# A change to a kernel

A Trainium2 kernel in Tile. Each change is traced through the code before it is run; then its result is given, and at the end why.

## The inputs

From the reference program:

~~~python
D_MODEL = 2048
BATCH = 1
SEQ = 256
DEPTH = 1
RET_H = 4
RET_DK = 256
RET_DV = 256
RET_W = RET_H * RET_DK
HG_H = 8
HG_DK = 128
HG_DV = 128
HG_W = HG_H * HG_DK
CHUNK = 128
IN_SIZES = [RET_W] * 4 + [HG_W] * 4 + [D_MODEL] * 2
IN_COLS = sum(IN_SIZES)
D_FF = 5632
CONV_W = 3
ROPE_BASE = 10000.0
NORM_EPS = 1e-6
HEAD_EPS = 1e-5
kernel_name = "hybrid_retention_hgrn2_convffn_adaln"
_drawn_inputs = setup_inputs
def setup_inputs(seed: int = 0) -> dict:
    key = jax.random.key(seed)
    ks = jax.random.split(key, 20)
    f32 = jnp.float32
    L = DEPTH
    nrm = lambda k, shape, scale: jax.random.normal(k, shape, f32) * scale
    x = nrm(ks[0], (BATCH, SEQ, D_MODEL), 1.0)
    c = nrm(ks[1], (BATCH, D_MODEL), 1.0)
    offset = jax.random.randint(ks[2], (BATCH, 1), 0, 1024, dtype=jnp.int32)
    positions = offset + jnp.arange(SEQ, dtype=jnp.int32)[None, :]
    return {
        "x": x,
        "c": c,
        "positions": positions,
        "w_ada": nrm(ks[3], (L, D_MODEL, 6 * D_MODEL), D_MODEL ** -0.5),
        "b_ada": nrm(ks[4], (L, 6 * D_MODEL), 0.01),
        "g_norm1": 1.0 + nrm(ks[5], (L, D_MODEL), 0.01),
        "w_in": nrm(ks[6], (L, D_MODEL, IN_COLS), D_MODEL ** -0.5),
        "w_ret_o": nrm(ks[7], (L, RET_H * RET_DV, D_MODEL), (RET_H * RET_DV) ** -0.5),
        "w_hg_o": nrm(ks[8], (L, HG_H * HG_DV, D_MODEL), (HG_H * HG_DV) ** -0.5),
        "w_out": nrm(ks[9], (L, D_MODEL, D_MODEL), D_MODEL ** -0.5),
        "hg_lb": nrm(ks[10], (L + 1, HG_W), 1.0),
        "g_norm2": 1.0 + nrm(ks[11], (L, D_MODEL), 0.01),
        "w_up": nrm(ks[12], (L, D_MODEL, 2 * D_FF), D_MODEL ** -0.5),
        "conv_w": nrm(ks[13], (L, CONV_W, 2 * D_FF), CONV_W ** -0.5),
        "conv_b": nrm(ks[14], (L, 2 * D_FF), 0.01),
        "w_down": nrm(ks[15], (L, D_FF, D_MODEL), D_FF ** -0.5),
        "g_final": 1.0 + nrm(ks[16], (D_MODEL,), 0.01),
    }
def setup_inputs(seed=0):
    import zlib
    import numpy as np
    out = dict(_drawn_inputs(seed))
    spreads = {}
    factors = {'b_ada': 3.334,
     'g_norm1': 8.0,
     'hg_lb': 3.11,
     'g_norm2': 8.0,
     'conv_b': 8.0,
     'g_final': 5.79}
    for name, (base, spread) in spreads.items():
        noise = np.random.default_rng([zlib.crc32(name.encode()), seed]).standard_normal(out[name].shape)
        drawn = base * np.exp(spread * noise) if base else spread * noise
        out[name] = __import__('jax').numpy.asarray(drawn.astype(out[name].dtype))
    for name, factor in factors.items():
        out[name] = (out[name] * factor).astype(out[name].dtype)
    return out
~~~

## The kernel

This version passes the check below. Parts that the changes do not touch are left out, as marked.

~~~python
import math
from collections import deque
from contextlib import ExitStack
import numpy as np
import concourse.bass as bass
import concourse.tile as tile
from concourse import mybir
from concourse._compat import with_exitstack
from concourse.masks import make_identity
F32 = mybir.dt.float32
F32R = mybir.dt.float32r
I32 = mybir.dt.int32
AF = mybir.ActivationFunctionType
ALU = mybir.AluOpType
P = 128
D = 2048
T = 256
NT = T // P
KT = D // P
RH, RD = 4, 256
HH, HD = 8, 128
W1 = 1024
FF = 5632
FT = FF // P
G = 512
NORM_EPS = 1e-6
# ... lines 27 to 35 stand in the diff
    a = np.float32(6.28125)
    b = np.float32(round((TWO_PI - float(a)) * 2**18) / 2**18)
    c = np.float32(TWO_PI - float(a) - float(b))
    return float(a), float(b), float(c)
class Kernel:
    def __init__(self, ctx, tc, a):
        self.tc, self.nc, self.a = tc, tc.nc, a
        self.consts = ctx.enter_context(tc.tile_pool(name="consts", bufs=1))
        self.wp = ctx.enter_context(tc.tile_pool(name="wp", bufs=1))
        self.sb = ctx.enter_context(tc.tile_pool(name="sb", bufs=1))
        self.ps = ctx.enter_context(tc.tile_pool(name="ps", bufs=1, space=bass.MemoryType.PSUM))
        self.back = deque()
        self.credit = 0.0
        self.n = 0
    def blk(self, shape, dtype=F32, name="b"):
        self.n += 1
        return self.sb.tile(shape, dtype, name=f"{name}_{self.n}", tag="k4", bufs=25)
    def s2(self, shape, dtype=F32, name="m"):
        self.n += 1
        return self.sb.tile(shape, dtype, name=f"{name}_{self.n}", tag="k2", bufs=5)
    def s1(self, shape, dtype=F32, name="h"):
        self.n += 1
        return self.sb.tile(shape, dtype, name=f"{name}_{self.n}", tag="k1", bufs=8)
    def small(self, shape, dtype=F32, name="s", bufs=4):
        self.n += 1
        return self.sb.tile(shape, dtype, name=f"{name}_{self.n}", tag=name, bufs=bufs)
    def pg(self):
        self.n += 1
        return self.ps.tile([P, G], F32, name=f"pg_{self.n}", tag="pg", bufs=4)
# ... lines 65 to 89 stand in the diff
        nc = self.nc
        w = raw.shape[2]
        self.n += 1
        wh = self.wp.tile([P, m, w], F32R, name=f"wh_{self.n}", tag="wh", bufs=4)
        wl = self.wp.tile([P, m, w], F32R, name=f"wl_{self.n}", tag="wl", bufs=4)
        nc.scalar.activation(wh, raw[:, i : i + m, :], AF.Copy)
# ... lines 96 to 129 stand in the diff
    def constants(self):
        nc, a, c = self.nc, self.a, self.consts
        self.ident = c.tile([P, P], F32, name="ident")
        make_identity(nc, self.ident)
        self.ones = c.tile([P, P], F32, name="ones")
        nc.vector.memset(self.ones, 1.0)
        self.eps1 = c.tile([P, 1], F32, name="eps1")
# ... lines 137 to 139 left out
        self.halfpi = c.tile([P, 1], F32, name="halfpi")
        nc.vector.memset(self.halfpi, math.pi / 2)
        self.sc = c.tile([P, KT], F32, name="sc")
        nc.scalar.dma_start(out=self.sc, in_=a["cT"])
        nc.scalar.activation(self.sc, self.sc, AF.Silu)
    def small_loads(self):
        nc, a, c = self.nc, self.a, self.consts
        def ld(name, shape, dt=F32):
            t = c.tile(shape, dt, name=name)
            nc.gpsimd.dma_start(out=t, in_=a[name])
            return t
# ... lines 151 to 158 stand in the diff
        self.decay = ld("decay", [P, RH, 3 * P])
        self.convw = ld("convw", [P, 4, 2 * FT])
    def rstd(self, ss, n, eps, cols, name="rs"):
        nc = self.nc
        r = self.small([P, cols], name=name)
        nc.scalar.activation(r, ss, AF.Sqrt, bias=eps, scale=1.0 / n)
# ... lines 165 to 210 stand in the diff
                for j in range(2 * m):
                    nc.tensor.matmul(ps[j][:, 0:1], lhsT=raw[:, i, j * P : (j + 1) * P], rhs=self.sc[:, k + i : k + i + 1], start=k + i == 0, stop=k + i == KT - 1)
        return [p[:, 0:1] for p in ps]
    def gemv(self, name, w):
# ... lines 215 to 221 stand in the diff
            raw = self.load(src[:, k : k + n, :], n, w)
            for i in range(n):
                s = self.sc[:, k + i : k + i + 1]
                if k + i == 0:
                    nc.vector.tensor_scalar(acc, raw[:, i, :], s, None, ALU.mult)
                else:
                    nc.vector.scalar_tensor_tensor(acc, raw[:, i, :], s, acc, ALU.mult, ALU.add)
            k += n
            yield n * (w * 1.05e-3 + 0.07)
        self.acc = acc
    def columns(self, acc, w):
# ... lines 233 to 287 stand in the diff
        self.lb1 = c.tile([P, HH], F32, name="lb1")
        m = self.small([P, HH], name="lbm", bufs=1)
        e = self.small([P, 2, HH], name="lbe", bufs=1)
        nc.vector.tensor_tensor(m, self.lbT[:, 0, :], self.lbT[:, 1, :], ALU.max)
        for i in range(2):
            nc.vector.tensor_tensor(e[:, i, :], self.lbT[:, i, :], m, ALU.subtract)
        nc.scalar.activation(e, e, AF.Exp)
        nc.vector.tensor_tensor(m, e[:, 0, :], e[:, 1, :], ALU.add)
        nc.vector.reciprocal(m, m)
        nc.vector.tensor_tensor(self.lb, e[:, 0, :], m, ALU.mult)
        nc.vector.tensor_scalar(self.lb1, self.lb, -1.0, 1.0, ALU.mult, ALU.add)
        yield 1.0
    def to_T(self, src, b):
        ps = self.po()
        for j in range(2):
            for t in range(NT):
                self.nc.tensor.transpose(ps[:, (2 * j + t) * P : (2 * j + t + 1) * P], src[:, t, (b + j) * P : (b + j + 1) * P], self.ident)
        return ps.rearrange("p (j t) -> p j t", j=2)
# ... lines 306 to 314 stand in the diff
        yield 0.8
        l0 = self.blk([P, 4, T], name="l0")
        l1 = self.blk([P, 4, T], name="l1")
        nc.vector.tensor_scalar(l0, f, 2.0**-62, None, ALU.max)
# ... lines 319 to 327 left out
        b = l1
        for h in range(4):
            for c in range(2):
                x = slice(c * P, (c + 1) * P)
# ... lines 332 to 340 stand in the diff
        qe = self.s2([P, 4, P], name="qe")
        nc.scalar.activation(qe, b[:, :, P:], AF.Exp)
        nc.vector.tensor_tensor(qe, qe, q[:, :, P:], ALU.mult)
        nc.vector.tensor_tensor(ke, b[:, :, P - 1 : P].to_broadcast([P, 4, P]), b[:, :, :P], ALU.subtract)
# ... lines 345 to 347 left out
        ps = self.po()
# ... lines 349 to 358 left out
        kt = self.blk([P, 4, T], name="kt")
        nc.gpsimd.memset(kt, 0.0)
        for lev, n in enumerate(LEVELS):
# ... lines 362 to 380 left out
            dst = at.rearrange("p h (c b u n) -> p (h c) b u n", c=2, u=2, n=n)[:, :, :, 1, :]
# ... lines 382 to 385 left out
        for t in range(NT):
            ps = self.po()
            for h in range(4):
                cols = slice(h * P, (h + 1) * P)
# ... lines 390 to 392 left out
            ss = self.small([P, 4], name="ssh")
            sq = self.s2([P, P], name="sqh")
            for h in range(4):
                nc.scalar.activation(sq, ps[:, h * P : (h + 1) * P], AF.Square, accum_out=ss[:, h : h + 1])
            r = self.rstd(ss, HD, self.eps2, 4, name="rsh")
            nc.vector.tensor_tensor(o[:, t, :].rearrange("p (h d) -> p h d", h=4), ps.rearrange("p (h d) -> p h d", h=4), r[:, :, None].to_broadcast([P, 4, P]), ALU.mult)
            yield 0.8
# ... lines 400 to 425 stand in the diff
            for u in range(2):
                nc.tensor.matmul(ps[:, :T], lhsT=kT[:, 2 * h + u, :P], rhs=qT[:, 2 * h + u, :], start=u == 0, stop=u == 1)
            for u in range(2):
                nc.tensor.matmul(ps[:, T : 3 * P], lhsT=kT[:, 2 * h + u, P:], rhs=qT[:, 2 * h + u, P:], start=u == 0, stop=u == 1)
# ... lines 430 to 432 left out
        for t in range(NT):
# ... lines 434 to 436 left out
            for h in range(2):
                cols = slice(h * RD, (h + 1) * RD)
# ... lines 439 to 449 left out
            for h in range(2):
                cols = slice(h * RD, (h + 1) * RD)
                nc.scalar.activation(o[:, t, cols], ps[:, cols], AF.Identity, bias=nb[:, h : h + 1], scale=r[:, h : h + 1])
            yield 1.2
        self.orr[hb] = o
# ... lines 455 to 460 stand in the diff
            ps = self.to_T(o, b)
# ... lines 462 to 479 stand in the diff
                if hT[k // 2] is None:
                    hT[k // 2] = self.blk([P, 2, 2 * T], F32R, name="hT")
# ... lines 482 to 614 stand in the diff
        for step in self.pieces(self.a["wup"][i], KT):
            for kt, wh, wl in step:
                act = h2T[kt // 2][:, kt % 2, :]
                for j in range(4):
# ... lines 619 to 625 stand in the diff
            y = self.s1([P, T], name="uy")
            u = self.s1([P, T], name="u")
            nc.scalar.activation(y, ps[j][:, T:], AF.Copy)
            nc.vector.tensor_tensor(y, y, ps[j][:, :T], ALU.add)
# ... lines 630 to 632 left out
            nc.vector.scalar_tensor_tensor(u[:, 2:], y[:, : T - 2], w[0], u[:, 2:], ALU.mult, ALU.add)
            if j < 2:
                nc.scalar.activation(u, u, AF.Silu)
            us.append(u)
# ... lines 637 to 662 stand in the diff
def _pack(w):
    k, n = w.shape
    return np.ascontiguousarray(w.reshape(k // P, P, n).transpose(1, 0, 2))
def _groups(w, starts):
    return np.stack([_pack(w[:, s : s + G]) for s in starts])
def _tables():
    t = np.arange(P)
    lmask = np.zeros((P, len(LEVELS), 64), np.int32)
    for i, n in enumerate(LEVELS):
        cols = t.reshape(-1, 2, n)[:, 1, :].reshape(-1)
# ... lines 673 to 678 left out
    full = np.where(diff >= 0, np.exp(np.maximum(diff, 0)[None] * log_g[:, None, None]), 0.0) * RD**-0.5
    decay = np.concatenate([full[:, :P, :], full[:, P:, P:]], axis=2).transpose(1, 0, 2)
    freq = np.float32(10000.0) ** (-np.arange(0, RD, 2, dtype=np.float32) / np.float32(RD))
    return {
# ... lines 683 to 710 stand in the diff
    for ci, m in enumerate(CHUNKS):
        rows = slice(k0 * P, (k0 + m) * P)
        out[f"wa{ci}"] = _groups(win[rows], ATT)
        k = k0
        for u, n in enumerate(ADA_UNITS[ci]):
            s = slice(k * P, (k + n) * P)
# ... lines 717 to 728 stand in the diff
    import concourse.bacc as bacc
    nc = bacc.Bacc("TRN2", target_bir_lowering=False, num_devices=1)
# ... lines 731 to 737 stand in the diff
def kernel(**inputs):
    from concourse.bass_utils import run_bass_kernel_spmd
# ... lines 740 to 743 stand in the diff
~~~

## The check

Each version is built for the chip and then run in the instruction-level simulator with its race detector on. The run must end, and the outputs must be finite and agree with the reference within bounds. A version can fail by a data race, a semaphore race, a deadlock, NaN or inf, wrong values, a read of memory that it has not written, or a refusal by the build. The simulator fills memory that was never written with NaN and refuses most reads of bytes that still belong to an earlier tile. Tile gives a tile its slot at its first write; tiles of one tag take their slots in the order in which the code first writes them, while other ready work may be reordered; a deadlock over slots is found when the kernel is built.

## Change 1, to the kernel above

~~~diff
--- before.py
+++ after.py
@@ -27,9 +27,11 @@
 HEAD_EPS = 1e-5
 CHUNKS = (2, 2, 3, 4, 5)
 ADA_UNITS = ((2,), (2,), (3,), (4,), (3, 2))
+GW = 2 * G
 C_RQ, C_RK, C_RV, C_RG, C_HQ, C_HF, C_HI, C_HG = (i * W1 for i in range(8))
 C_GA, C_GB = 8 * W1, 8 * W1 + D
 ATT = (C_HF, C_HF + G, C_HQ, C_HQ + G, C_HI, C_HI + G, C_RQ, C_RQ + G, C_RK, C_RK + G, C_RV, C_RV + G)
+ROWS = (C_HI, C_HI + G, C_RV, C_RV + G)
 LEVELS = (64, 32, 16, 8, 4, 2, 1)
 TWO_PI = 2.0 * math.pi
 def _two_pi_parts():
@@ -65,25 +67,32 @@
     def po(self):
         self.n += 1
         return self.ps.tile([P, G], F32, name=f"po_{self.n}", tag="po", bufs=4)
-    def start(self, gen):
-        self.back.append(gen)
+    def start(self, gen, cost):
+        self.back.append([gen, cost])
         return gen
-    def pump(self, us):
-        self.credit = min(self.credit + us, 4.0)
+    def pace(self, steps, cost=None):
+        total = sum(c for _, c in self.back) if cost is None else cost
+        self.rate = total / max(steps, 1)
+        self.credit = 0.0
+    def turn(self):
+        gen = self.back[0]
+        try:
+            c = next(gen[0])
+            gen[1] -= c
+            return c
+        except StopIteration:
+            self.back.popleft()
+            return 0.0
+    def pump(self, part=1.0):
+        self.credit += self.rate * part
         while self.back and self.credit > 0:
-            try:
-                self.credit -= next(self.back[0])
-            except StopIteration:
-                self.back.popleft()
-    def finish(self, gen):
-        while gen in self.back:
-            try:
-                next(self.back[0])
-            except StopIteration:
-                self.back.popleft()
+            self.credit -= self.turn()
+    def finish(self, *gens):
+        while any(g is b[0] for b in self.back for g in gens):
+            self.turn()
     def load(self, src, m, w):
         self.n += 1
-        raw = self.wp.tile([P, m, w], F32, name=f"raw_{self.n}", tag="raw", bufs=4)
+        raw = self.wp.tile([P, m, w], F32, name=f"raw_{self.n}", tag="raw", bufs=9)
         self.nc.sync.dma_start(out=raw, in_=src)
         return raw
     def split(self, raw, i, m):
@@ -96,34 +105,44 @@
         nc.vector.tensor_tensor(wl, raw[:, i : i + m, :], wh.bitcast(F32), ALU.subtract)
         return wh, wl
     def pieces(self, src, kts):
-        done = 0
-        while done < kts:
-            m = min(4, kts - done)
-            if kts - done == 5:
-                m = 3
-            raw = self.load(src[:, done : done + m, :], m, G)
-            for i in range(0, m, 2):
-                s = min(2, m - i)
-                wh, wl = self.split(raw, i, s)
-                yield [(done + i + j, wh[:, j, :], wl[:, j, :]) for j in range(s)]
-            done += m
-    def mm3(self, ps, hT, kt, t, wh, wl, start, stop):
-        nc = self.nc
-        blk, j = hT[kt // 2], kt % 2
-        hi = blk[:, j, t * P : (t + 1) * P]
-        lo = blk[:, j, T + t * P : T + (t + 1) * P]
-        nc.tensor.matmul(ps, lhsT=hi, rhs=wh, start=start, stop=False)
-        nc.tensor.matmul(ps, lhsT=hi, rhs=wl, start=False, stop=False)
-        nc.tensor.matmul(ps, lhsT=lo, rhs=wh, start=False, stop=stop)
-    def group(self, src, hT, kt0, kts, rate):
+        for k in range(0, kts, 2):
+            m = min(2, kts - k)
+            raw = self.load(src[:, k : k + m, :], m, G)
+            wh, wl = self.split(raw, 0, m)
+            yield [(k + j, wh[:, j, :], wl[:, j, :]) for j in range(m)]
+    def rows(self, src, hT, kt0, kts):
+        nc = self.nc
         ps = [self.pg(), self.pg()]
         for step in self.pieces(src, kts):
             for kt, wh, wl in step:
+                act = hT[(kt0 + kt) // 2][:, (kt0 + kt) % 2, :]
                 for t in range(NT):
-                    self.mm3(ps[t], hT, kt0 + kt, t, wh, wl, kt == 0, kt == kts - 1)
-            self.pump(rate * len(step) / 2)
+                    hi = act[:, t * P : (t + 1) * P]
+                    lo = act[:, T + t * P : T + (t + 1) * P]
+                    nc.tensor.matmul(ps[t], lhsT=hi, rhs=wh, start=kt == 0, stop=False)
+                    nc.tensor.matmul(ps[t], lhsT=hi, rhs=wl, start=False, stop=False)
+                    nc.tensor.matmul(ps[t], lhsT=lo, rhs=wh, start=False, stop=kt == kts - 1)
+            self.pump(len(step) / 2)
         return ps
-    def put_split(self, dst, src, via=None):
+    def mm_cols(self, ps, act, kt, wh, wl, last, toks=slice(0, T)):
+        nc = self.nc
+        n = toks.stop - toks.start
+        hi, lo = act[:, toks], act[:, T + toks.start : T + toks.stop]
+        for j in range(4):
+            cs = slice(j * P, (j + 1) * P)
+            out = ps[j // 2][:, j % 2 * T + toks.start : j % 2 * T + toks.stop]
+            first = kt == 0 and j % 2 == 0 and toks.start == 0
+            nc.tensor.matmul(out, lhsT=wh[:, cs], rhs=hi, start=first, stop=False, skip_group_check=True)
+            nc.tensor.matmul(out, lhsT=wh[:, cs], rhs=lo, start=False, stop=False, skip_group_check=True)
+            nc.tensor.matmul(out, lhsT=wl[:, cs], rhs=hi, start=False, stop=last, skip_group_check=True)
+    def cols(self, src, hT, kt0, kts):
+        ps = [self.pg(), self.pg()]
+        for step in self.pieces(src, kts):
+            for kt, wh, wl in step:
+                self.mm_cols(ps, hT[(kt0 + kt) // 2][:, (kt0 + kt) % 2, :], kt, wh, wl, kt == kts - 1)
+            self.pump(len(step) / 2)
+        return ps
+    def put_split(self, dst, src):
         nc = self.nc
         nc.scalar.activation(dst[:, :T], src, AF.Copy)
         nc.vector.tensor_tensor(dst[:, T:], src, dst[:, :T].bitcast(F32), ALU.subtract)
@@ -151,8 +170,8 @@
         self.badaT = ld("badaT", [P, 6, KT])
         self.gn1 = ld("gn1", [P, KT])
         self.gn2 = ld("gn2", [P, KT])
-        self.pos = ld("pos", [P, NT], I32)
-        self.freq = ld("freq", [P, P])
+        self.gf = ld("gf", [P, KT])
+        self.freq = ld("freq", [P, 1])
         self.lbT = ld("lbT", [P, 2, HH])
         self.lmask = ld("lmask", [P, len(LEVELS), 64], I32)
         self.dmask = ld("dmask", [P, P], I32)
@@ -165,46 +184,40 @@
         nc.vector.reciprocal(r, r)
         return r
     def load_x(self):
-        out = []
-        for t in range(NT):
-            row = [self.blk([P, 2 * G], name="x") for _ in range(2)]
-            for u in range(2):
-                self.nc.sync.dma_start(out=row[u], in_=self.a["x"][t * P : (t + 1) * P, 2 * u * G : 2 * (u + 1) * G])
-            out.append(row)
+        out = [self.blk([P, 4, T], name="xT") for _ in range(4)]
+        for i in range(4):
+            self.nc.sync.dma_start(out=out[i], in_=self.a["xT"][:, 4 * i : 4 * i + 4, :])
         return out
+    def total(self, ps, parts):
+        for i, z in enumerate(parts):
+            self.nc.tensor.matmul(ps, lhsT=self.ones, rhs=z, start=i == 0, stop=i == len(parts) - 1)
+    def token_rstd(self, ps):
+        r = self.s1(list(ps.shape), name="tr")
+        self.nc.scalar.activation(r, ps, AF.Sqrt, bias=self.eps1, scale=1.0 / D)
+        self.nc.vector.reciprocal(r, r)
+        return r
     def norm_x(self):
         nc = self.nc
-        xr = self.load_x()
-        for t in range(NT):
-            ss = self.small([P, 2], name="ss2")
-            s = self.small([P, 1], name="ss")
-            for u in range(2):
-                sq = self.blk([P, 2 * G], name="sq")
-                nc.scalar.activation(sq, xr[t][u], AF.Square, accum_out=ss[:, u : u + 1])
-            nc.vector.tensor_tensor(s, ss[:, 0:1], ss[:, 1:2], ALU.add)
-            r = self.rstd(s, D, self.eps1, 1)
-            for u in range(2):
-                nc.vector.tensor_scalar(xr[t][u], xr[t][u], r, None, ALU.mult)
-        self.xrT = [self.blk([P, 4, T], name="xrT") for _ in range(4)]
-        for k in range(0, KT, 2):
-            ps = self.rows_T(xr, k)
-            dst = self.xrT[k // 4][:, k % 4 : k % 4 + 2, :]
-            if k % 4:
-                nc.vector.tensor_copy(dst, ps)
-            else:
-                nc.scalar.activation(dst, ps, AF.Copy)
-    def rows_T(self, x, k):
-        ps = self.po()
-        for j in range(2):
-            for t in range(NT):
-                src = x[t][(k + j) // 8][:, (k + j) % 8 * P : ((k + j) % 8 + 1) * P]
-                self.nc.tensor.transpose(ps[:, (2 * j + t) * P : (2 * j + t + 1) * P], src, self.ident)
-        return ps.rearrange("p (j t) -> p j t", j=2)
+        self.xrT = self.load_x()
+        sq = []
+        for i in range(4):
+            z = self.blk([P, 4, T], name="sq")
+            nc.scalar.activation(z, self.xrT[i], AF.Square)
+            sq.append(z)
+        for i in range(1, 4):
+            nc.vector.tensor_tensor(sq[0], sq[0], sq[i], ALU.add)
+        nc.vector.tensor_tensor(sq[0][:, :2, :], sq[0][:, :2, :], sq[0][:, 2:, :], ALU.add)
+        nc.vector.tensor_tensor(sq[0][:, 0, :], sq[0][:, 0, :], sq[0][:, 1, :], ALU.add)
+        ps = self.po()[:, :T]
+        self.total(ps, [sq[0][:, 0, :]])
+        r = self.token_rstd(ps)
+        for i in range(4):
+            nc.vector.tensor_tensor(self.xrT[i], self.xrT[i], r[:, None, :].to_broadcast([P, 4, T]), ALU.mult)
     def ada_pe(self, name, m):
         nc = self.nc
         ps = [self.pg() for _ in range(2 * m)]
         w = 2 * m * P
-        per = D // w
+        per = GW // w
         for k in range(0, KT, per):
             raw = self.load(self.a[name][:, k : k + per, :], per, w)
             for i in range(per):
@@ -215,7 +228,7 @@
         nc = self.nc
         acc = self.blk([P, w], name="acc")
         src = self.a[name]
-        per = D // w
+        per = GW // w
         k = 0
         while k < KT:
             n = min(per, KT - k)
@@ -233,55 +246,52 @@
         ps = self.po()
         for j in range(w // P):
             self.nc.tensor.matmul(ps[:, j : j + 1], lhsT=acc[:, j * P : (j + 1) * P], rhs=self.ones[:, 0:1], start=True, stop=True)
-        return [ps[:, j : j + 1] for j in range(w // P)]
+        return ps
     def scale_shift(self, cols, k0, m, sc, sh, blk_sc, blk_sh, gn):
         nc = self.nc
-        for j in range(m):
-            k = slice(k0 + j, k0 + j + 1)
-            nc.vector.tensor_tensor(sc[:, k], cols[j], self.badaT[:, blk_sc, k], ALU.add)
-            nc.vector.tensor_tensor(sh[:, k], cols[m + j], self.badaT[:, blk_sh, k], ALU.add)
         k = slice(k0, k0 + m)
+        for z, b, at in ((sc, blk_sc, 0), (sh, blk_sh, m)):
+            if isinstance(cols, list):
+                for j in range(m):
+                    nc.vector.tensor_tensor(z[:, k0 + j : k0 + j + 1], cols[at + j], self.badaT[:, b, k0 + j : k0 + j + 1], ALU.add)
+            else:
+                nc.vector.tensor_tensor(z[:, k], cols[:, at : at + m], self.badaT[:, b, k], ALU.add)
         nc.vector.scalar_tensor_tensor(sc[:, k], sc[:, k], 1.0, gn[:, k], ALU.add, ALU.mult)
-    def ada_gate(self, name, block):
-        nc = self.nc
-        out = []
+    def gate_cols(self, name, block):
+        gate = self.consts.tile([P, KT], F32, name=name)
+        self.gate[name] = gate
+        for j in range(2):
+            yield from self.gemv(f"{name}_{j}", GW)
+            k = slice(8 * j, 8 * j + 8)
+            nc = self.nc
+            nc.vector.tensor_tensor(gate[:, k], self.columns(self.acc, GW)[:, :8], self.badaT[:, block, k], ALU.add)
+            yield 0.1
+    def ada2(self):
         for j in range(4):
-            gate = self.small([P, G], name="gate", bufs=4)
-            nc.gpsimd.dma_start(out=gate, in_=self.a["bada_rows"][block : block + 1, j * G : (j + 1) * G].to_broadcast([P, G]))
-            yield from self.gemv(f"{name}{j}", G)
-            ps = self.po()
-            nc.tensor.matmul(ps, lhsT=self.ones, rhs=self.acc, start=True, stop=True)
-            nc.vector.tensor_tensor(gate, gate, ps, ALU.add)
-            out.append(gate)
-            yield 0.7
-        self.gate = out
-    def ada2(self):
-        for j in range(8):
-            yield from self.gemv(f"ada2_{j}", G)
-            self.scale_shift(self.columns(self.acc, G), 2 * j, 2, self.sc2, self.sh2, 4, 3, self.gn2)
-            yield 0.8
+            yield from self.gemv(f"ada2_{j}", GW)
+            self.scale_shift(self.columns(self.acc, GW), 4 * j, 4, self.sc2, self.sh2, 4, 3, self.gn2)
+            yield 0.3
     def trig(self):
         nc, c = self.nc, self.consts
-        self.cos = c.tile([P, NT, 2 * P], F32, name="cos")
-        self.sin = c.tile([P, NT, 2 * P], F32, name="sin")
-        posf = self.small([P, NT], name="posf", bufs=1)
-        nc.vector.tensor_copy(posf, self.pos)
-        ang = self.s1([P, NT, P], name="ang")
-        n = self.s1([P, NT, P], name="n")
-        for t in range(NT):
-            nc.vector.tensor_scalar(ang[:, t, :], self.freq, posf[:, t : t + 1], None, ALU.mult)
+        self.cos = c.tile([P, T], F32, name="cos")
+        self.sin = c.tile([P, T], F32, name="sin")
+        pos = self.s1([P, T], I32, name="pos")
+        nc.gpsimd.dma_start(out=pos, in_=self.a["pos"].to_broadcast([P, T]))
+        ang = self.s1([P, T], name="ang")
+        n = self.s1([P, T], name="n")
+        nc.vector.tensor_copy(ang, pos)
+        nc.vector.tensor_scalar(ang, ang, self.freq, None, ALU.mult)
         magic = 12582912.0
         nc.vector.tensor_scalar(n, ang, 1.0 / TWO_PI, magic, ALU.mult, ALU.add)
         nc.vector.tensor_scalar(n, n, magic, None, ALU.subtract)
-        yield 1.5
+        yield 1.0
         for part in _two_pi_parts():
             nc.vector.scalar_tensor_tensor(ang, n, -part, ang, ALU.mult, ALU.add)
         nc.vector.tensor_scalar(ang, ang, 3.1415925, -3.1415925, ALU.min, ALU.max)
         nc.scalar.activation(n, ang, AF.Abs)
-        for u in range(2):
-            nc.scalar.activation(self.sin[:, :, u * P : (u + 1) * P], ang, AF.Sin)
-            nc.scalar.activation(self.cos[:, :, u * P : (u + 1) * P], n, AF.Sin, bias=self.halfpi, scale=-1.0)
-        yield 1.5
+        nc.scalar.activation(self.sin, ang, AF.Sin)
+        nc.scalar.activation(self.cos, n, AF.Sin, bias=self.halfpi, scale=-1.0)
+        yield 1.3
     def lower_bound(self):
         nc, c = self.nc, self.consts
         self.lb = c.tile([P, HH], F32, name="lb")
@@ -306,9 +316,7 @@
     def hgrn(self, hb, hf, hq, v):
         nc = self.nc
         f = self.blk([P, 4, T], name="f")
-        for h in range(0, 4, 2):
-            nc.scalar.activation(f[:, h : h + 2, :], self.to_T(hf, h), AF.Sigmoid)
-        yield 0.1
+        nc.scalar.activation(f, hf, AF.Sigmoid)
         for h in range(4):
             g = 4 * hb + h
             nc.vector.tensor_scalar(f[:, h, :], f[:, h, :], self.lb1[:, g : g + 1], self.lb[:, g : g + 1], ALU.mult, ALU.add)
@@ -332,9 +340,7 @@
                 nc.vector.tensor_tensor_scan(b[:, h, x], self.ones, l0[:, h, x], 0.0, ALU.mult, ALU.add)
             yield 0.7
         q = self.blk([P, 4, T], name="q")
-        for h in range(0, 4, 2):
-            nc.scalar.activation(q[:, h : h + 2, :], self.to_T(hq, h), AF.Silu)
-        yield 0.1
+        nc.scalar.activation(q, hq, AF.Silu)
         at = self.blk([P, 4, T], name="at")
         nc.gpsimd.memset(at, 0.0)
         ke = self.s2([P, 4, P], name="ke")
@@ -400,26 +406,21 @@
         self.oh[hb] = o
     def rope(self, src):
         nc = self.nc
-        rot = self.blk([P, NT, G], name="rot")
-        tmp = self.blk([P, NT, G], name="rtmp")
-        cos, sin = (z[:, :, None, :].to_broadcast([P, NT, 2, RD]) for z in (self.cos, self.sin))
-        s, r, b = (z.rearrange("p t (h d) -> p t h d", h=2) for z in (src, rot, tmp))
-        nc.vector.tensor_tensor(r, s, cos, ALU.mult)
+        tmp = self.blk([P, 4, T], name="rtmp")
+        cos, sin = (z[:, None, :].to_broadcast([P, 4, T]) for z in (self.cos, self.sin))
+        nc.vector.tensor_tensor(tmp, src, sin, ALU.mult)
         yield 1.1
-        nc.vector.tensor_tensor(b, s, sin, ALU.mult)
+        nc.vector.tensor_tensor(src, src, cos, ALU.mult)
         yield 1.1
-        nc.vector.tensor_tensor(r[:, :, :, :P], r[:, :, :, :P], b[:, :, :, P:], ALU.subtract)
-        nc.vector.tensor_tensor(r[:, :, :, P:], r[:, :, :, P:], b[:, :, :, :P], ALU.add)
+        s, t = (z.rearrange("p (h u) t -> p h u t", u=2) for z in (src, tmp))
+        nc.vector.tensor_tensor(s[:, :, 0, :], s[:, :, 0, :], t[:, :, 1, :], ALU.subtract)
+        nc.vector.tensor_tensor(s[:, :, 1, :], s[:, :, 1, :], t[:, :, 0, :], ALU.add)
         yield 1.2
-        dst = self.blk([P, 4, T], name="rotT")
-        for b in range(0, 4, 2):
-            nc.scalar.activation(dst[:, b : b + 2, :], self.to_T(rot, b), AF.Copy)
-        yield 0.1
-        return dst
     def retention(self, hb, rq, rk, v):
         nc = self.nc
-        qT = yield from self.rope(rq)
-        kT = yield from self.rope(rk)
+        yield from self.rope(rq)
+        yield from self.rope(rk)
+        qT, kT = rq, rk
         st = self.blk([P, 2, 3 * P], name="st")
         for h in range(2):
             ps = self.po()
@@ -455,6 +456,7 @@
     def gated(self, o, gate):
         nc = self.nc
         nc.vector.tensor_tensor(o, o, gate, ALU.mult)
+        yield 1.1
         out = []
         for b in range(0, 4, 2):
             og = self.blk([P, 2, 2 * T], F32R, name="og")
@@ -462,18 +464,21 @@
             for j in range(2):
                 self.put_split(og[:, j, :], ps[:, j, :])
             out.append(og)
+            yield 0.8
         return out
     def run(self):
         nc, a = self.nc, self.a
         c = self.consts
+        self.rate = 0.0
+        self.gate = {}
         self.constants()
+        self.norm_x()
         self.small_loads()
         s1 = c.tile([P, KT], F32, name="s1")
         t1 = c.tile([P, KT], F32, name="t1")
         self.sc2 = c.tile([P, KT], F32, name="sc2")
         self.sh2 = c.tile([P, KT], F32, name="sh2")
         self.oh, self.orr = [None, None], [None, None]
-        self.norm_x()
         hT = [None] * 8
         def make_h(k0, m):
             for k in range(k0, k0 + m):
@@ -482,133 +487,134 @@
                 h = self.s1([P, T], name="h")
                 nc.scalar.activation(h, self.xrT[k // 4][:, k % 4, :], AF.Identity, bias=t1[:, k : k + 1], scale=s1[:, k : k + 1])
                 self.put_split(hT[k // 2][:, k % 2, :], h)
-        cols = self.ada_pe("ada1_0", 2)
-        self.scale_shift(cols, 0, 2, s1, t1, 1, 0, self.gn1)
+        self.scale_shift(self.ada_pe("ada1_0", 2), 0, 2, s1, t1, 1, 0, self.gn1)
         make_h(0, 2)
         def ada1(ci, k0):
             for u, m in enumerate(ADA_UNITS[ci]):
                 yield from self.gemv(f"ada1_{ci}" + ("b" if u else ""), 2 * m * P)
                 self.scale_shift(self.columns(self.acc, 2 * m * P), k0, m, s1, t1, 1, 0, self.gn1)
-                yield 1.0
+                yield 0.4
                 make_h(k0, m)
                 yield 0.4 * m
                 k0 += m
         k0 = 0
-        accs = []
-        gens = []
+        accs, gens = [], []
+        last = len(CHUNKS) - 1
         for ci, m in enumerate(CHUNKS):
-            last = ci == len(CHUNKS) - 1
             nxt = None
-            if not last:
-                nxt = self.start(ada1(ci + 1, k0 + m))
             if ci == 0:
-                self.start(self.trig())
-                self.start(self.lower_bound())
-            for gi in range(len(ATT)):
-                ps = self.group(a[f"wa{ci}"][gi], hT, k0, m, 100.0 if not last else 1.3)
+                self.start(self.trig(), 2.3)
+                self.start(self.lower_bound(), 1.0)
+            if ci < last:
+                nxt = self.start(ada1(ci + 1, k0 + m), 5.2 * CHUNKS[ci + 1])
+                self.pace(len(ATT) * ((m + 1) // 2) - 2)
+            else:
+                self.pace(6 * ((m + 1) // 2), 11.0)
+            for gi, col0 in enumerate(ATT):
+                rows = col0 in ROWS
+                ps = (self.rows if rows else self.cols)(a[f"wa{ci}"][gi], hT, k0, m)
                 if ci == 0:
-                    accs.append(self.blk([P, NT, G], name="p"))
-                for t in range(NT):
-                    dst = accs[gi][:, t, :]
+                    accs.append(self.blk([P, NT, G] if rows else [P, 4, T], name="p"))
+                dst = accs[gi] if rows else accs[gi].rearrange("p (u j) t -> p u (j t)", u=2)
+                for t in range(2):
                     if ci == 0:
-                        nc.scalar.activation(dst, ps[t], AF.Copy)
+                        nc.scalar.activation(dst[:, t, :], ps[t], AF.Copy)
                     else:
-                        nc.vector.tensor_tensor(dst, dst, ps[t], ALU.add)
-                if last and gi in (4, 5):
+                        nc.vector.tensor_tensor(dst[:, t, :], dst[:, t, :], ps[t], ALU.add)
+                if ci == last and gi in (4, 5):
                     hb = gi - 4
-                    gens.append(self.start(self.hgrn(hb, accs[hb], accs[2 + hb], accs[4 + hb])))
-                if last and gi in (10, 11):
+                    gens.append(self.start(self.hgrn(hb, accs[hb], accs[2 + hb], accs[4 + hb]), 31.0))
+                if ci == last and gi in (10, 11):
                     hb = gi - 10
-                    gens.append(self.start(self.retention(hb, accs[6 + hb], accs[8 + hb], accs[10 + hb])))
+                    gens.append(self.start(self.retention(hb, accs[6 + hb], accs[8 + hb], accs[10 + hb]), 11.0))
             if nxt:
                 self.finish(nxt)
             k0 += m
         self.xrT = None
         del accs
-        gates = []
-        mg = []
-        for j in range(8):
-            ps = self.group(a["wb"][j], hT, 0, KT, 1.3)
+        self.pace(64 + 16)
+        gates, sgb, sga = [], [], []
+        for j in range(4):
+            ps = self.rows(a["wb"][j], hT, 0, KT)
             gt = self.blk([P, NT, G], name="gt")
             for t in range(NT):
-                nc.scalar.activation(gt[:, t, :], ps[t], AF.Silu if j < 4 else AF.Sigmoid)
-            (gates if j < 4 else mg).append(gt)
-        ogA, ogB = [], []
-        for hb in range(2):
-            self.finish(gens[hb])
-            ogB += self.gated(self.oh[hb], gates[hb])
-        for hb in range(2):
-            self.finish(gens[2 + hb])
-            ogA += self.gated(self.orr[hb], gates[2 + hb])
-        ada_g1 = self.start(self.ada_gate("gate1_", 2))
-        ada_2 = self.start(self.ada2())
+                nc.scalar.activation(gt[:, t, :], ps[t], AF.Silu)
+            gates.append(gt)
+        og = [[], []]
+        def gating(i):
+            for hb in range(2):
+                og[i] += yield from self.gated((self.oh, self.orr)[i][hb], gates[2 * i + hb])
+        gens.append(self.start(gating(0), 5.6))
+        gens.append(self.start(gating(1), 5.6))
+        g1 = self.start(self.gate_cols("gate1", 2), 36.0)
+        ada2 = self.start(self.ada2(), 73.0)
+        for j in range(8):
+            ps = self.cols(a["wab"][j], hT, 0, KT)
+            gt = self.blk([P, 4, T], name="gt")
+            for t in range(2):
+                nc.scalar.activation(gt[:, 2 * t : 2 * t + 2, :], ps[t].rearrange("p (j t) -> p j t", j=2), AF.Sigmoid)
+            (sgb if j < 4 else sga).append(gt)
+        hT = None
+        self.finish(*gens)
+        self.pace(16 + 16 + 32)
         for j in range(4):
-            ps = self.group(a["whg"][j], ogB, 0, 8, 1.3)
-            for t in range(NT):
-                nc.vector.tensor_tensor(mg[j][:, t, :], mg[j][:, t, :], ps[t], ALU.mult)
+            ps = self.cols(a["whg"][j], og[0], 0, 8)
+            for t in range(2):
+                z = sgb[j][:, 2 * t : 2 * t + 2, :]
+                nc.vector.tensor_tensor(z, z, ps[t].rearrange("p (j t) -> p j t", j=2), ALU.mult)
+        og[0] = None
         mT = []
         for j in range(4):
-            ps = self.group(a["wga"][j], hT, 0, KT, 1.3)
-            sga = self.blk([P, NT, G], name="sga")
-            for t in range(NT):
-                nc.scalar.activation(sga[:, t, :], ps[t], AF.Sigmoid)
-            ps = self.group(a["wret"][j], ogA, 0, 8, 1.3)
-            for t in range(NT):
-                nc.vector.tensor_tensor(sga[:, t, :], sga[:, t, :], ps[t], ALU.mult)
-                nc.vector.tensor_tensor(mg[j][:, t, :], mg[j][:, t, :], sga[:, t, :], ALU.add)
-            for b in range(0, 4, 2):
-                ps = self.to_T(mg[j], b)
-                z = self.blk([P, 2, 2 * T], F32R, name="mT")
+            ps = self.cols(a["wret"][j], og[1], 0, 8)
+            for t in range(2):
+                z, y = (x[j][:, 2 * t : 2 * t + 2, :] for x in (sga, sgb))
+                nc.vector.tensor_tensor(z, z, ps[t].rearrange("p (j t) -> p j t", j=2), ALU.mult)
+                nc.vector.tensor_tensor(z, z, y, ALU.add)
+                m = self.blk([P, 2, 2 * T], F32R, name="mT")
                 for i in range(2):
-                    self.put_split(z[:, i, :], ps[:, i, :])
-                mT.append(z)
-        self.finish(ada_g1)
-        gate1 = self.gate
+                    self.put_split(m[:, i, :], z[:, i, :])
+                mT.append(m)
+        og = sga = sgb = None
+        self.finish(g1)
         x1 = self.load_x()
-        ss = [self.small([P, 4], name="ss4") for _ in range(NT)]
+        sqs = None
         for j in range(4):
-            ps = self.group(a["wout"][j], mT, 0, KT, 1.3)
-            for t in range(NT):
-                self.residual(x1, t, j, ps[t], gate1, ss[t])
-        self.finish(ada_2)
-        xr = []
-        for t in range(NT):
-            r = self.row_rstd(ss[t])
-            z = [self.blk([P, 2 * G], name="xr1") for _ in range(2)]
-            for u in range(2):
-                nc.vector.tensor_scalar(z[u], x1[t][u], r, None, ALU.mult)
-            xr.append(z)
+            ps = self.cols(a["wout"][j], mT, 0, KT)
+            self.residual(x1[j], ps, "gate1", j)
+            sq = self.blk([P, 4, T], name="sq")
+            nc.scalar.activation(sq, x1[j], AF.Square)
+            if j == 0:
+                sqs = sq
+            elif j < 3:
+                nc.vector.tensor_tensor(sqs, sqs, sq, ALU.add)
+        mT = None
+        self.finish(ada2)
+        ps = self.po()[:, :T]
+        self.total(ps, [z[:, i, :] for z in (sqs, sq) for i in range(4)])
+        r = self.token_rstd(ps)
         h2T = []
-        for k in range(0, KT, 2):
-            ps = self.rows_T(xr, k)
-            z = self.blk([P, 2, 2 * T], F32R, name="h2T")
-            for j in range(2):
-                h = self.s1([P, T], name="h")
-                nc.scalar.activation(h, ps[:, j, :], AF.Identity, bias=self.sh2[:, k + j : k + j + 1], scale=self.sc2[:, k + j : k + j + 1])
-                self.put_split(z[:, j, :], h)
-            h2T.append(z)
-        ada_g2 = self.start(self.ada_gate("gate2_", 5))
+        for k in range(KT):
+            if k % 2 == 0:
+                h2T.append(self.blk([P, 2, 2 * T], F32R, name="h2T"))
+            dst = h2T[k // 2][:, k % 2, :]
+            kk = slice(k, k + 1)
+            h = self.s1([P, T], name="h")
+            nc.vector.scalar_tensor_tensor(h, x1[k // 4][:, k % 4, :], self.sc2[:, kk], r, ALU.mult, ALU.mult)
+            nc.scalar.activation(dst[:, :T], h, AF.Identity, bias=self.sh2[:, kk])
+            nc.vector.scalar_tensor_tensor(dst[:, T:], h, self.sh2[:, kk], dst[:, :T].bitcast(F32), ALU.add, ALU.subtract)
+        g2 = self.start(self.gate_cols("gate2", 5), 36.0)
+        self.pace(8 * (FT // 2) + 40)
         gT = []
         for i in range(FT // 2):
             if i % 2 == 0:
                 gT.append(self.blk([P, 4, T], name="gT"))
             self.up_group(i, h2T, gT)
-        self.finish(ada_g2)
-        gf = [self.blk([P, 2 * G], name="gf") for _ in range(2)]
-        for u in range(2):
-            nc.gpsimd.dma_start(out=gf[u], in_=a["gf"][:, 2 * u * G : 2 * (u + 1) * G].to_broadcast([P, 2 * G]))
-        self.down(gT, x1, self.gate, gf)
-    def residual(self, x, t, j, ps, gate, ss):
-        nc = self.nc
-        y = self.s2([P, G], name="y")
-        dst = x[t][j // 2][:, j % 2 * G : (j % 2 + 1) * G]
-        nc.vector.tensor_tensor(y, ps, gate[j], ALU.mult)
-        nc.vector.tensor_tensor(dst, dst, y, ALU.add)
-        nc.scalar.activation(y, dst, AF.Square, accum_out=ss[:, j : j + 1])
-    def row_rstd(self, ss):
-        s = self.small([P, 1], name="ss")
-        self.nc.vector.tensor_reduce(s, ss, mybir.AxisListType.X, ALU.add)
-        return self.rstd(s, D, self.eps1, 1)
+        h2T = None
+        self.down(gT, x1, g2)
+    def residual(self, x, ps, gate, j):
+        for i in range(4):
+            g = self.gate[gate][:, 4 * j + i : 4 * j + i + 1]
+            self.nc.vector.scalar_tensor_tensor(x[:, i, :], ps[i // 2][:, i % 2 * T : (i % 2 + 1) * T], g, x[:, i, :], ALU.mult, ALU.add)
     def up_group(self, i, h2T, gT):
         nc = self.nc
         ps = [self.pg() if i % 2 else self.po() for _ in range(4)]
@@ -619,7 +625,7 @@
                     cs = slice(j * P, (j + 1) * P)
                     nc.tensor.matmul(ps[j], lhsT=wh[:, cs], rhs=act, start=kt == 0, stop=False)
                     nc.tensor.matmul(ps[j][:, :T], lhsT=wl[:, cs], rhs=act[:, :T], start=False, stop=kt == KT - 1)
-            self.pump(0.8 * len(step) / 2)
+            self.pump(len(step) / 2)
         us = []
         for j in range(4):
             ct = 2 * i + j if j < 2 else FT + 2 * i + j - 2
@@ -637,26 +643,38 @@
         for j in range(2):
             kt = 2 * i + j
             nc.vector.tensor_tensor(gT[kt // 4][:, kt % 4, :], us[j], us[2 + j], ALU.mult)
-    def down(self, gT, x1, gate2, gf):
+    def down(self, gT, x1, g2):
         nc, a = self.nc, self.a
-        ps = [[self.pg() for _ in range(4)], [self.po() for _ in range(4)]]
-        for kt in range(FT):
-            gs = self.s2([P, 2 * T], F32R, name="gs")
-            self.put_split(gs, gT[kt // 4][:, kt % 4, :])
-            raw = self.load(a["wdown"][kt], 4, G)
-            for h in range(2):
-                wh, wl = self.split(raw, 2 * h, 2)
-                for j in range(2):
-                    for t in range(NT):
-                        self.mm3(ps[t][2 * h + j], [gs[:, None, :]], 0, t, wh[:, j, :], wl[:, j, :], kt == 0, kt == FT - 1)
-        for t in range(NT):
-            ss = self.small([P, 4], name="ss4")
-            for j in range(4):
-                self.residual(x1, t, j, ps[t][j], gate2, ss)
-            r = self.row_rstd(ss)
-            for u in range(2):
-                nc.vector.scalar_tensor_tensor(x1[t][u], x1[t][u], r, gf[u], ALU.mult, ALU.mult)
-                nc.sync.dma_start(out=a["out"][t * P : (t + 1) * P, 2 * u * G : 2 * (u + 1) * G], in_=x1[t][u])
+        gs = []
+        sqs = None
+        for j in range(4):
+            ps = [self.pg(), self.pg()]
+            for step in self.pieces(a["wdown"][j], FT):
+                for kt, wh, wl in step:
+                    if j == 0:
+                        if kt % 2 == 0:
+                            gs.append(self.blk([P, 2, 2 * T], F32R, name="gs"))
+                        self.put_split(gs[kt // 2][:, kt % 2, :], gT[kt // 4][:, kt % 4, :])
+                    self.mm_cols(ps, gs[kt // 2][:, kt % 2, :], kt, wh, wl, kt == FT - 1)
+                self.pump(len(step) / 2)
+            if j == 0:
+                self.finish(g2)
+                gT = None
+            self.residual(x1[j], ps, "gate2", j)
+            sq = self.blk([P, 4, T], name="sq")
+            nc.scalar.activation(sq, x1[j], AF.Square)
+            if j == 0:
+                sqs = sq
+            elif j < 3:
+                nc.vector.tensor_tensor(sqs, sqs, sq, ALU.add)
+        ps = self.po()[:, :T]
+        self.total(ps, [z[:, i, :] for z in (sqs, sq) for i in range(4)])
+        r = self.token_rstd(ps)
+        for k in range(KT):
+            z = x1[k // 4][:, k % 4, :]
+            nc.vector.scalar_tensor_tensor(z, z, self.gf[:, k : k + 1], r, ALU.mult, ALU.mult)
+            if k % 4 == 3:
+                nc.sync.dma_start(out=a["out"][:, k - 3 : k + 1, :], in_=x1[k // 4])
 @with_exitstack
 def layer_kernel(ctx: ExitStack, tc: tile.TileContext, aps):
     Kernel(ctx, tc, aps).run()
@@ -683,28 +701,27 @@
         "lmask": lmask,
         "dmask": dmask,
         "decay": np.ascontiguousarray(decay, dtype=np.float32),
-        "freq": np.ascontiguousarray(np.broadcast_to(freq.astype(np.float32), (P, P))),
+        "freq": np.ascontiguousarray(freq.astype(np.float32).reshape(P, 1)),
     }
 def _arrays(x, c, positions, w_ada, b_ada, g_norm1, w_in, w_ret_o, w_hg_o, w_out, hg_lb, g_norm2, w_up, conv_w, conv_b, w_down, g_final):
     cols = lambda v: np.ascontiguousarray(v.reshape(-1, P).T)
     wada, win, wup = w_ada[0], w_in[0], w_up[0]
     out = {
-        "x": x[0],
+        "xT": _pack(np.ascontiguousarray(x[0].T)),
         "cT": cols(c[0]),
-        "pos": np.ascontiguousarray(positions[0].reshape(NT, P).T),
+        "pos": positions.reshape(1, T),
         "badaT": np.ascontiguousarray(b_ada[0].reshape(6, KT, P).transpose(2, 0, 1)),
-        "bada_rows": b_ada[0].reshape(6, D),
         "gn1": cols(g_norm1[0]),
         "gn2": cols(g_norm2[0]),
         "lbT": np.ascontiguousarray(hg_lb.reshape(2, HH, P).transpose(2, 0, 1)),
         "convw": np.ascontiguousarray(np.concatenate([conv_w[0], conv_b], axis=0).reshape(4, 2 * FT, P).transpose(2, 0, 1)),
-        "gf": g_final.reshape(1, D),
-        "wb": _groups(win, [C_HG, C_HG + G, C_RG, C_RG + G] + [C_GB + j * G for j in range(4)]),
-        "wga": _groups(win, [C_GA + j * G for j in range(4)]),
+        "gf": cols(g_final),
+        "wb": _groups(win, [C_HG, C_HG + G, C_RG, C_RG + G]),
+        "wab": _groups(win, [z + j * G for z in (C_GB, C_GA) for j in range(4)]),
         "whg": _groups(w_hg_o[0], [j * G for j in range(4)]),
         "wret": _groups(w_ret_o[0], [j * G for j in range(4)]),
         "wout": _groups(w_out[0], [j * G for j in range(4)]),
-        "wdown": np.ascontiguousarray(w_down[0].reshape(FT, P, 4, G)),
+        "wdown": _groups(w_down[0], [j * G for j in range(4)]),
         "wup": np.stack([_pack(np.concatenate([wup[:, 2 * i * P : 2 * (i + 1) * P], wup[:, FF + 2 * i * P : FF + 2 * (i + 1) * P]], axis=1)) for i in range(FT // 2)]),
     }
     k0 = 0
@@ -717,12 +734,12 @@
             out[f"ada1_{ci}" + ("b" if u else "")] = _pack(np.concatenate([wada[:, D:][:, s], wada[:, s]], axis=1))
             k += n
         k0 += m
+    for j in range(2):
+        out[f"gate1_{j}"] = _pack(wada[:, 2 * D + j * GW : 2 * D + (j + 1) * GW])
+        out[f"gate2_{j}"] = _pack(wada[:, 5 * D + j * GW : 5 * D + (j + 1) * GW])
     for j in range(4):
-        out[f"gate1_{j}"] = _pack(wada[:, 2 * D + j * G : 2 * D + (j + 1) * G])
-        out[f"gate2_{j}"] = _pack(wada[:, 5 * D + j * G : 5 * D + (j + 1) * G])
-    for j in range(8):
-        s = slice(2 * j * P, 2 * (j + 1) * P)
-        out[f"ada2_{j}"] = _pack(np.concatenate([wada[:, 4 * D :][:, s], wada[:, 3 * D :][:, s]], axis=1))
+        s = slice(4 * j * P, 4 * (j + 1) * P)
+        out[f"ada2_{j}"] = _pack(np.concatenate([wada[:, 4 * D : 5 * D][:, s], wada[:, 3 * D : 4 * D][:, s]], axis=1))
     out.update(_tables())
     return out
 def build(shapes):
@@ -731,7 +748,7 @@
     aps = {}
     for name, (shape, dtype) in shapes.items():
         aps[name] = nc.dram_tensor(f"in_{name}", shape, mybir.dt.from_np(np.dtype(dtype)), kind="ExternalInput").ap()
-    aps["out"] = nc.dram_tensor("out_0", (T, D), F32, kind="ExternalOutput").ap()
+    aps["out"] = nc.dram_tensor("out_0", (P, KT, T), F32, kind="ExternalOutput").ap()
     with tile.TileContext(nc) as tc:
         layer_kernel(tc, aps)
     return nc
@@ -740,4 +757,4 @@
     arrays = _arrays(**{k: np.asarray(v) for k, v in inputs.items()})
     nc = build({k: (v.shape, v.dtype) for k, v in arrays.items()})
     r = run_bass_kernel_spmd(nc, [{f"in_{k}": v for k, v in arrays.items()}], core_ids=[0])
-    return r.results[0]["out_0"].reshape(1, T, D)
+    return np.ascontiguousarray(np.asarray(r.results[0]["out_0"]).transpose(2, 1, 0)).reshape(1, T, D)
~~~

### Trace

1. Hunks in order.
   - Constants: adds `GW` = 1024 and `ROWS`.
   - Pump: `start`, `pace`, `turn`, `finish` now carry costs. Tag `raw` goes from 4 to 9 slots.
   - `pieces`: loads of 2 row tiles. New `rows`, `mm_cols`, `cols` on PSUM tag `pg`.
   - Loads: `gf` and `freq` change shape; `xT` is stored feature-major in four `k4` tiles.
   - `norm_x`: ones-matmul sum in `po`, then `token_rstd` in `k1`.
   - `ada_pe`, `gemv`, `columns`, `scale_shift`: 1024-wide units. `gate_cols` fills a [P,16] const.
   - `trig`, `hgrn`, `rope`, `retention`: transposed layout, rope in place; `gated` adds two yields.
   - `run`: new order of groups, gates as `k4` tiles, new pacing.
   - `residual`, `down`: column form; `down` now holds a list `gs` of `k4` tiles.
   - Host arrays and output layout follow.

2. `raw` size. `pieces` loads [P,2,512] fp32, 4 KiB. The ada loads have `per = GW // w`: w=512 gives 2, w=768 gives 1, w=1024 gives 1, all at most 4 KiB. Nine slots take 36 KiB against 4 × 8 KiB before. The `gate` tag (4 × 2 KiB) goes, and `cos`/`sin` shrink from 2 KiB to 1 KiB each. The printed tags do not grow in total, so space closes here.

3. `mm_cols`: does a group's start bit clear a neighbour? `ps[0]` holds j=0 at columns 0:256 and j=1 at 256:512. `first` is true only for kt=0, j even. The Trainium skill's PSUM page says a start clears the bits of the whole bank and leaves data, and a matmul without it overwrites where the bit is clear. For j=0: start, add, add. For j=1: the first matmul finds clear bits and overwrites, then adds. At kt=1 all add. j=2 and j=3 repeat this in `ps[1]`. Both halves share partitions but have disjoint columns, so the sums hold.

4. Evacuation shape. Accumulators of [P,4,T] are viewed as `"p (u j) t -> p u (j t)"`, giving [P,2,512]; `dst[:, t, :]` takes bank t. Feature tile 2u+j lands at its place. `sgb` slices 2t:2t+2 match the same map.

5. Ada units. `ada2_j` concatenates 512 scale and 512 shift columns, and `columns` yields 8 values; `cols[:, 0:4]` and `cols[:, 4:8]` match m=4. `columns` writes each PSUM column by one matmul with start and stop, so nothing accumulates across a later clear. `gate_cols` covers 8j..8j+7. `self.gate[name]` is registered before the gemv, and `finish(g1)` drains it before `residual`.

6. `norm_x`: the square tiles sum down to `sq[0][:, 0, :]`; the ones matmul gives every partition the token total. `self.eps1` and `self.ones` come from `constants()`, which precedes. `xrT` is multiplied by r broadcast over 4 tiles. Rope: `tmp` takes src·sin before src is overwritten by src·cos; halves u=0 and u=1 are 128 wide each, so one [P,T] table serves both. Values close.

7. `k4` slots, first phase. `blk` is printed with `bufs=25` outside any hunk. In chunk 3: `xrT` at most 4, `hT` at most 8, `accs` 12 make at most 24, plus one gemv `acc` = 25. `acc` is last read in `columns`, before the next is written. It fits.

8. `k4` in the gate phase. When `hgrn` for hb=1 runs: `hT` 8, `oh[0]` 1, `accs` 5 to 11 are 7, plus f, l1, q, at, kt, plus growing `gt`. With five `gt` this is 26. Is that a cycle? A `gt` write can wait while the level loop, whose `kt` already has its slot, runs on and frees f, l1, q and kt. Those printed instructions need no slot behind the `gt`. Some lines of the level loop are left out, so this remains only a residual doubt.

9. Middle phase. `og` 8, `sgb` 4, `sga` 4 and an `acc` make 17. Later `mT` 8, `x1` 4, squares and `acc` stay well below 25. In the up phase: `h2T` 8, `x1` 4, `gT` 11 (22 groups, one tile per two) and `acc` make 24. It fits.

10. `down`. At j=0, for even kt: `gs.append(self.blk([P, 2, 2 * T], F32R, name="gs"))`. One tile is 2 × 512 × 4 = 4096 bytes in tag `k4`. `FT` = 5632/128 = 44, so 22 such tiles are made. When does each die? `self.mm_cols(ps, gs[kt // 2][:, kt % 2, :], ...)` runs for every j in 0..3, so `gs[0]` is still read at j=3, kt=1. No `gs` tile can be released during j=0.

11. What else holds `k4` then? `x1`, four tiles, loaded and updated by the first residual. `self.residual(x1[j], ps, "gate2", j)` reads them only after each full j loop, and the output DMA comes after everything. So 4 are pinned throughout.

12. First trips. Entering: `x1` 4 + `gT` 11 = 15, `h2T` released after the last up group. kt=0: `gs[0]`, 16. kt=2: `gs[1]`, 17. After kt=3 `gT[0]` is fully read: 16. Each four kt add two `gs` and free one `gT`. Middle, after kt=23: 12 `gs`, 5 `gT`, 4 `x1` = 21. After kt=35: 18 + 2 + 4 = 24. kt=36: `gs[18]`, 25. kt=38: `gs[19]` needs a 26th slot while `gT[9]` is still to be read at kt=38 and 39.

13. Could reordering rescue it? At kt=38, slots are held by 19 `gs`, `gT[9]`, `gT[10]` and 4 `x1` = 25. The remaining reads of `gT[9]` write into `gs[19]` itself, and those of `gT[10]` into `gs[20]` and `gs[21]`. The `gs` tiles wait for j=1 to 3, whose column groups also read `gs[19]` at kt=38. `x1[0]` waits for the j=0 bank to complete kt=43. Every holder waits on the tile that waits for a slot. Ignoring `gT` altogether, 22 + 4 = 26 still exceeds 25. Background gemv work can only add an `acc`. The cycle is independent of timing.

14. Does the old text explain the difference? It took `gs` from `s2`, one [P,2T] at a time, with all eight banks open, so nothing piled up. The new form re-reads the activations per output group and keeps them.

15. Remaining places. Final scaling reads x1, `gf` in SBUF and r in SBUF, one vector instruction each; the out view [P,4,T] matches the DRAM shape (P, KT, T), and the host transpose (2,1,0) gives T, KT, P. These are sound.

16. Weighing. The only certain fault is the slot cycle in `down`: 22 `gs` and 4 `x1` tiles on 25 slots of `k4`, first blocked at `gs[19]`. It is expected to be found at build time, before any simulated value exists. The doubt of step 8 would lead to the same kind of failure. The forecast is a deadlock.

Verdict before the run: it deadlocks (chance of passing: 3 in 100).

### Result

The version deadlocked.

~~~text
DeadlockException: Deadlock detected!
Tile e_638_4626 (needed by I-4627, InstTensorTensor from kernel.py::372) is waiting for a slot of tag 'k4' of pool 'sb' (bufs=25); all of that tag's slots are held by at_585_4145, f_560_3953, gt_549_3893, gt_575_4080, gt_605_4272, gt_630_4551, hT_162_1059, hT_165_1068, hT_23_226, hT_266_1736, hT_269_1745, hT_330_2181, hT_369_2493, hT_90_628, kt_600_4245, l1_564_3978, oh_544_3877, p_103_683, p_66_468, p_72_507, p_78_546, p_84_585, p_93_637, p_98_660, q_584_4143.
Tile pg_687_5138 (needed by I-5146, InstMatmult from kernel.py::135) is waiting for a slot of tag 'pg' of pool 'ps' (bufs=4); all of that tag's slots are held by pg_631_4554, pg_632_4555, pg_657_4843, pg_658_4844.
Tile wh_703_5284 (needed by I-5286, InstActivation from kernel.py::104) is waiting for a slot of tag 'wh' of pool 'wp' (bufs=4); all of that tag's slots are held by wh_690_5142, wh_696_5191, wh_699_5223, wh_701_5253.
Tile raw_738_5612 (needed by I-5613, InstDMACopy from kernel.py::96) is waiting for a slot of tag 'raw' of pool 'wp' (bufs=9); all of that tag's slots are held by raw_702_5282, raw_704_5314, raw_707_5346, raw_709_5376, raw_714_5412, raw_716_5444, raw_718_5474, raw_723_5517, raw_731_5564.
If the tiles on a line above must be live at the same time, raise bufs= for their tag or give some of them another tag.
  line 758, in kernel: nc = build({k: (v.shape, v.dtype) for k, v in arrays.items()})
  line 752, in build: with tile.TileContext(nc) as tc:
~~~

## Trying a fix

Tile `e_638`, from a left-out line, likely of the level loop, waits on `k4`. The 25 holders are 8 `hT`, 7 `p`, `oh_544`, `f`, `l1`, `q`, `at`, `kt` and 4 `gt`. With three `gt` plus an `e` the total is 25; `gt_630` takes that last slot while `hgrn` for hb=1 still runs. The gates wait for `gating`, queued behind it. Step 8 held that the loop needs no slot. The new `pace(64 + 16)` lets the gates overtake that work. The repair bounds the gates by order, not by pace: both `hgrn` generators end before the third `gt`. Steps 12 and 13 name a second cycle in `down`: 22 `gs` and 4 `x1` exceed 25, and two square tiles make 28. A rotating `s2` tile per row tile, split afresh for each `j`, removes it.

~~~diff
--- before.py
+++ after.py
@@ -537,4 +537,6 @@
         for j in range(4):
             ps = self.rows(a["wb"][j], hT, 0, KT)
+            if j == 2:
+                self.finish(*gens[:2])
             gt = self.blk([P, NT, G], name="gt")
             for t in range(NT):
@@ -646,5 +648,4 @@
     def down(self, gT, x1, g2):
         nc, a = self.nc, self.a
-        gs = []
         sqs = None
         for j in range(4):
@@ -652,13 +653,10 @@
             for step in self.pieces(a["wdown"][j], FT):
                 for kt, wh, wl in step:
-                    if j == 0:
-                        if kt % 2 == 0:
-                            gs.append(self.blk([P, 2, 2 * T], F32R, name="gs"))
-                        self.put_split(gs[kt // 2][:, kt % 2, :], gT[kt // 4][:, kt % 4, :])
-                    self.mm_cols(ps, gs[kt // 2][:, kt % 2, :], kt, wh, wl, kt == FT - 1)
+                    gs = self.s2([P, 2 * T], F32R, name="gs")
+                    self.put_split(gs, gT[kt // 4][:, kt % 4, :])
+                    self.mm_cols(ps, gs, kt, wh, wl, kt == FT - 1)
                 self.pump(len(step) / 2)
             if j == 0:
                 self.finish(g2)
-                gT = None
             self.residual(x1[j], ps, "gate2", j)
             sq = self.blk([P, 4, T], name="sq")
~~~

With two `gt`, the second `hgrn` peaks at 24 tiles of `k4`. The later peak is 8 `hT`, 8 `og`, 7 sigmoid tiles and one `acc`, 24. `down` holds 4 `x1`, 11 `gT`, two squares and an `acc`, 18; `gs` is 2 KiB, the size of a `k2` slot, so space is unchanged. The risks are left-out lines that take more `k4` tiles, and a value or build fault that the deadlock hid. A pass is likely. Chance of passing: 80 in 100.

The patched version passed the check.

The run confirms that the patched version builds and passes; it was not run on a chip. The patch cures the fault for the check. It gives up, in the traced order, the interleaving of the second `hgrn` with the fourth gate group and all that follows it; the pump in `rows` for `j == 2` still runs before `finish`. By the count above, three `gt` and an `e` fit in 25 slots, so the wait stands one gate earlier than that count needs. It also gives up the `gs` list: each row tile is split four times. Neither hunk was tested alone. One `e` at a time is a guess at left-out lines. "two squares and an `acc`, 18" is false: `finish(g2)` precedes the squares, so 17.

## Why change 1 failed

The rule, from the check: tiles of one tag get their slots in the order of their first writes. A `gt` written ahead of the generator's next tile keeps its slot while the generator waits, so the live tiles of both must fit together.

Only pacing spaced them. `self.pace(6 * ((m + 1) // 2), 11.0)` grants 12 × 2.5 × 11/18 = 18.3 in the last chunk, and `self.pace(64 + 16)` at most 84/80 a step, 33.6 in the 32 steps of the gate groups. The sum, at most 51.9, is short of the two `hgrn` budgets, 62. The earlier kernel's 1.3 per step granted at least 22.75 + 41.6 = 64.35, which likely protected it.

In `down` the rule is that a tile which every `j` reads is held until its read in the last one, so the whole list must fit beside `x1`, whatever the pace.

On a chip. The build stops while the instructions are being ordered, so no program exists and nothing reaches a chip.

The trace in hindsight. The outcome was reached by a wrong cause. Step 7 counts too many tiles: the last gemv `acc` of that phase is read before the eighth `hT` is written, and `xrT[0]` to `xrT[2]` have had their last reads by then, so its peak in chunk 3 is 21, not 25. Steps 10 to 13 decided it on `down`, but the build stopped earlier. Step 16 is false: "first blocked at `gs[19]`"; the message shows `e_638`, with 4 `gt` tiles. Step 16's "The only certain fault" is also false. Step 8 counted nearly the same holders, then rested on printed instructions that "need no slot behind the `gt`"; a left-out line, likely of the level loop, did need one. The `down` arithmetic stands: 19 + 2 + 4 = 25 at `gs[19]`, though no run reached it. The patched version no longer keeps the `gs` list, so its pass does not test that count.

To carry over. When a change retunes how background generators interleave with a foreground loop on one slot tag, count the live tiles of both at each foreground first write. Where those foreground tiles are freed only by work queued behind the generator, leave room for the most tiles that the unfinished generator will still hold at once.
